# A change to a kernel

A Trainium2 kernel in Tile. Each change is traced through the code before it is run; then its result is given, and at the end why.

## The inputs

From the reference program:

~~~python
D_MODEL = 1024
BATCH = 1
SEQ = 256
DEPTH = 2
GRID_W = 64
CTX_LEN = 256
ATT_HEADS = 8
ATT_KV_HEADS = 2
ATT_HEAD_DIM = 64
ATT_GROUP = ATT_HEADS // ATT_KV_HEADS
WINDOW = 128
ATT_BLOCK = 128
ATT_SPAN = ATT_BLOCK + 2 * WINDOW
ROPE_THETA = 10000.0
ML_HEADS = 4
ML_QK_DIM = 64
ML_V_DIM = 128
ML_CHUNK = 64
ML_CONV = 5
GATE_CAP = 15.0
ATT_WIDTH = ATT_HEADS * ATT_HEAD_DIM
ATT_KV_WIDTH = ATT_KV_HEADS * ATT_HEAD_DIM
ML_QK_WIDTH = ML_HEADS * ML_QK_DIM
ML_WIDTH = ML_HEADS * ML_V_DIM
ML_GATES = 4 * ML_HEADS
MIX_WIDTH = ATT_WIDTH + ML_WIDTH
SPLIT_SIZES = (ATT_WIDTH, ATT_KV_WIDTH, ATT_KV_WIDTH, ML_QK_WIDTH, ML_QK_WIDTH, ML_WIDTH, ML_WIDTH, ML_GATES)
IN_WIDTH = ATT_WIDTH + 2 * ATT_KV_WIDTH + 2 * ML_QK_WIDTH + 2 * ML_WIDTH + ML_GATES
FFN_DIM = 2816
N_EXPERTS = 8
TOP_K = 2
EPS = 1e-6
HEAD_DIM = 64
N_MIX_HEADS = D_MODEL // HEAD_DIM
CONV_WIDTH = D_MODEL // 4
CONV_GROUPS = CONV_WIDTH // HEAD_DIM
RET_HEADS = (N_MIX_HEADS - CONV_GROUPS) // 2
def setup_inputs(seed=0):
    out = dict(first_inputs(seed))
    for name, value in second_inputs(seed + 1).items():
        if name != "x":
            out[name + "_2"] = value
    return out
def setup_inputs(seed=0):
    import zlib
    import numpy as np
    out = dict(_drawn_inputs(seed))
    spreads = {}
    factors = {'norm1_g': 3.488,
     'norm2_g': 3.143,
     'conv_b': 7.092,
     'attn_sink': 8.0,
     'g_att': 5.706,
     'g_ml': 7.583,
     'b_router': 8.0,
     'rel_bias_2': 5.198}
    for name, (base, spread) in spreads.items():
        noise = np.random.default_rng([zlib.crc32(name.encode()), seed]).standard_normal(out[name].shape)
        drawn = base * np.exp(spread * noise) if base else spread * noise
        out[name] = jnp.asarray(drawn.astype(out[name].dtype))
    for name, factor in factors.items():
        out[name] = (out[name] * factor).astype(out[name].dtype)
    return out
~~~

## The kernel

This version passes the check below. Parts that the changes do not touch are left out, as marked.

~~~python
from contextlib import ExitStack, contextmanager
import numpy as np
import concourse.bass as bass
import concourse.tile as tile
from concourse import mybir
from concourse.bass import ds
from concourse._compat import with_exitstack
F32 = mybir.dt.float32
F32R = mybir.dt.float32r
BF = mybir.dt.bfloat16
I32 = mybir.dt.int32
U32 = mybir.dt.uint32
AF = mybir.ActivationFunctionType
ALU = mybir.AluOpType
AX = mybir.AxisListType.X
PSUM = bass.MemoryType.PSUM
D = 1024
KC = 8
S = 256
T = 512
FF = 2816
NFC = FF // 128
NEG = -1.0e30
ALPHA = (2.0 * 2) ** 0.25
# ... lines 25 to 31 stand in the diff
            ("conv_w_2", 12), ("ffn_conv_w_2", 132)]
VEC = {}
_o = 0
for _n, _r in VEC_ROWS:
    VEC[_n] = _o
    _o += _r
NV = _o
CBLOB = {}
_o = 0
for _n, _w in [("ident", 128), ("UO", 256), ("OL", 256), ("MF", 256), ("MB", 256), ("rope_p", 128),
               ("rope_c", 256), ("rope_s", 256), ("iota", 128)]:
    CBLOB[_n] = (_o, _w)
    _o += _w
NCB = _o
NC1 = 384
CBLOB2 = {}
_o = 0
for _n, _w in [("rot_p", 128), ("rot_c", 256), ("rot_s", 256), ("decay", 1536), ("anti", 128),
               ("buck", 384)]:
    CBLOB2[_n] = (_o, _w)
    _o += _w
NCB2 = _o
def constants():
    f = np.float32
    a = np.zeros((128, NCB), f)
    def put(n, v):
        o, w = CBLOB[n]
        a[:v.shape[0], o:o + w] = v
    i = np.arange(128)
    U = (i[:, None] <= i[None, :]).astype(f)
    L = (i[:, None] >= i[None, :]).astype(f)
    one = np.ones((128, 128), f)
    zero = np.zeros((128, 128), f)
    put("ident", np.eye(128, dtype=f))
    put("UO", np.concatenate([U, one], 1))
    put("OL", np.concatenate([one, L], 1))
    put("MF", np.concatenate([np.where(U > 0, f(0), f(NEG)), zero], 1))
    put("MB", np.concatenate([zero, np.where(L > 0, f(0), f(NEG))], 1))
    P = np.zeros((128, 128), f)
    for m in range(128):
        b, d = divmod(m, 32)
        if d < 16:
            P[b * 32 + d + 16, m] = -1
        else:
            P[b * 32 + d - 16, m] = 1
    put("rope_p", P)
    t = np.arange(S)
    inv = (f(10000.0) ** (-np.arange(16, dtype=f) / f(16))).astype(f)
    ang = np.zeros((64, S), f)
    for d in range(64):
        pos = (t // 64 if d < 32 else t % 64).astype(f)
        ang[d] = pos * inv[d % 16]
    ang = np.concatenate([ang, ang], 0)
    put("rope_c", np.cos(ang).astype(f))
    put("rope_s", np.sin(ang).astype(f))
    put("iota", np.broadcast_to(i.astype(f), (128, 128)))
    a2 = np.zeros((128, NCB2), f)
    def put2(n, v):
        o, w = CBLOB2[n]
        a2[:v.shape[0], o:o + w] = v
    P = np.zeros((128, 128), f)
    for m in range(128):
        b, d = divmod(m, 64)
        if d < 32:
            P[b * 64 + d + 32, m] = -1
        else:
            P[b * 64 + d - 32, m] = 1
    put2("rot_p", P)
    inv = (f(10000.0) ** (-np.arange(0, 64, 2, dtype=f) / f(64))).astype(f)
    ang = np.zeros((64, S), f)
    for d in range(64):
        ang[d] = t.astype(f) * inv[d % 32]
    ang = np.concatenate([ang, ang], 0)
    put2("rot_c", np.cos(ang).astype(f))
    put2("rot_s", np.sin(ang).astype(f))
    dec = np.zeros((128, 6, S), f)
    for h in range(6):
        lg = np.log(f(1.0) - f(2.0) ** f(-5.0 - h)).astype(f)
        diff = (t[None, :] - i[:, None]).astype(f)
        dec[:, h] = np.where(diff >= 0, np.exp(np.maximum(diff, 0) * lg), 0).astype(f) * f(0.125)
# ... lines 112 to 175 left out
def tile_kernel(ctx, tc, A, out, dbg=None, stop=None, mark=lambda s: None):
    nc = tc.nc
    V, SC, PE, GP = nc.vector, nc.scalar, nc.tensor, nc.gpsimd
# ... lines 179 to 188 left out
    def bank(tag="A"):
        return ps.tile([128, 512], F32, name="bk" + tag, tag=tag, bufs=NB[tag])
# ... lines 191 to 202 left out
        return vec[:, VEC[n] + j:VEC[n] + j + k]
    ident = C("ident")
    ones = C("UO", 128)
    small = cst.tile([128, 8], F32, name="small")
    for i, e in enumerate(EPS + (4 * EPS[1],)):
        V.memset(small[:, (0, 1, 3)[i]:(0, 1, 3)[i] + 1], e)
    V.memset(small[:, 2:3], 1.0)
    eps6, eps5, one1 = small[:, 0:1], small[:, 1:2], small[:, 2:3]
    rings = [(ring, 3, 8)]
    seq = {"raw": 0, "hl": 0}
    def slot(kind, dt):
        which = 1 if kind == "raw" else 2
        turn = seq[kind] % sum(r[which] for r in rings)
        seq[kind] += 1
        for r in rings:
            if turn < r[which]:
                return r[0].tile([128, 2048 if kind == "raw" else 1024], dt, name=kind, tag=kind, bufs=r[which])
            turn -= r[which]
    def load(name, i, layer=None):
        offs, tot = piece_offsets(name)
        o, n, w = offs[i]
        src = A[name]
        raw = slot("raw", F32)
        base = o + (layer or 0) * tot
        nc.sync.dma_start(raw[:, :n * w], bass.AP(tensor=src.tensor, offset=src.offset + base,
                                                   ap=[[n * w, 128], [1, n * w]]))
        return raw, n, w
    ahead = {}
    def prefetch(name, i, layer=None):
        ahead[name, i, layer] = load(name, i, layer)
    def piece(name, i, layer=None):
        raw, n, w = ahead.pop((name, i, layer), None) or load(name, i, layer)
        g = -(-n // -(-n // (1024 // w)))
        H, L = [], []
        for k in range(0, n, g):
            m = min(g, n - k) * w
            hi, lo = slot("hl", F32R), slot("hl", F32R)
            r = raw[:, k * w:k * w + m]
            SC.copy(hi[:, :m], r)
            V.tensor_sub(lo[:, :m], r, hi[:, :m].bitcast(F32))
            for j in range(0, m, w):
                H.append(hi[:, j:j + w])
                L.append(lo[:, j:j + w])
        return H, L
    def mm3(o, wh, wl, xh, xl, start, stop):
        PE.matmul(o, wh, xh, start=start, stop=False)
        PE.matmul(o, wh, xl, start=False, stop=False)
        PE.matmul(o, wl, xh, start=False, stop=stop)
    def mm3t(o, th, tl, wh, wl, start, stop):
        PE.matmul(o, th, wh, start=start, stop=False)
        PE.matmul(o, th, wl, start=False, stop=False)
        PE.matmul(o, tl, wh, start=False, stop=stop)
    def hilo(hi, lo, src, scale=None):
        SC.copy(hi, src)
        V.tensor_sub(lo, src, hi.bitcast(F32))
    cur = {}
    def t2k(name, dt=F32):
        return cur["w"].tile([128, 512], dt, name=name, tag="t2k", bufs=cur["n2"])
    def t1k(name, dt=F32):
        return cur["w"].tile([128, 256], dt, name=name, tag="t1k", bufs=cur["n1"])
    def big(name, shape=(4, T), dt=F32R):
        return cur["b"].tile([128] + list(shape), dt, name=name, tag="big", bufs=cur["nb"])
    @contextmanager
    def phase(name, nb, n2, n1):
        with tc.tile_pool(name=name, bufs=1, reuse_waits="tile") as p:
            old = dict(cur)
            cur.update(b=p, w=p, nb=nb, n2=n2, n1=n1)
            yield p
            cur.clear()
            cur.update(old)
    condT = cst.tile([128, 2, KC], F32, name="condT")
    SC.activation(condT.rearrange("p a b -> p (a b)"), vec[:, VEC["c"]:VEC["c"] + 16], AF.Silu)
    cond4 = cst.tile([128, KC, 4], F32R, name="cond4")
    cv = condT.rearrange("p a b -> p b a")
    V.tensor_copy(cond4[:, :, 0:2], cv)
    V.tensor_sub(cond4[:, :, 2:4], cv, cond4[:, :, 0:2].bitcast(F32))
    sel = cst.tile([4, 2], F32, name="sel")
    V.tensor_add(sel, C("ident", 0, 2)[0:4], C("ident", 2, 4)[0:4])
    mod = [cst.tile([128, 48, 2], F32, name=f"mod{l}") for l in range(2)]
    turns = []
# ... lines 283 to 289 stand in the diff
            if whole:
                raw, n, w = got
                for kc in range(KC):
                    PE.matmul(p[0:2, :256], condT[:, :, kc], raw[:, kc * w:(kc + 1) * w], start=kc == 0, stop=kc == KC - 1)
                m, sm = 2, ident[0:2, 0:2]
            else:
                wh, wl = got
                for kc in range(KC):
                    PE.matmul(p[0:4, :256], cond4[:, kc, :], wh[kc], start=kc == 0, stop=False)
                    PE.matmul(p[0:4, :256], cond4[:, kc, :], wl[kc], start=False, stop=kc == KC - 1)
                m, sm = 4, sel
            g = ring.tile([4, 256], F32, name="modr", tag="modr", bufs=2)
# ... lines 302 to 319 stand in the diff
        a = cst.tile([128, KC, 2], F32, name=f"A{l}{which}")
        j = 8 if which == 1 else 32
        gv = vcol(g, 8 * l, 8)[:, :, None].to_broadcast([128, KC, 2])
        V.scalar_tensor_tensor(a, mod[l][:, j:j + 8, :], 1.0, gv, op0=ALU.add, op1=ALU.mult)
        return a, mod[l][:, j - 8:j, :]
    def rstd_of(o, p, eps):
        t = rows("sq", o.shape[-1])
        a = SC.activation(o, p, AF.Abs_reciprocal_sqrt, bias=small[:, eps:eps + 1])
        V.scalar_tensor_tensor(t, p, EPS[eps], o, op0=ALU.add, op1=ALU.mult)
        V.scalar_tensor_tensor(t, t, -0.5, o, op0=ALU.mult, op1=ALU.mult)
        return a, V.scalar_tensor_tensor(o, t, 1.5, o, op0=ALU.add, op1=ALU.mult)
    def early_table(src):
        SC.activation(small[:, 4:5], src[:, 0:1], AF.Abs_reciprocal_sqrt, bias=small[:, 0:1])
    def rows(name, N):
        return ring.tile([128, 512], F32, name=name, tag=name, bufs=2 if name == "sq" else 1)[:, :N]
    def act_pair():
        out = []
        for nm in ("acth", "actl"):
            t = [big(nm), big(nm)]
            out.append([t[c // 4][:, c % 4, :] for c in range(KC)])
        return out
    def halves(N):
        return [(s, slice(s * S, (s + 1) * S)) for s in range(N // S)]
    def big8(name, dt=F32):
        t = [big(name, dt=dt), big(name, dt=dt)]
        return [t[c // 4][:, c % 4, :] for c in range(KC)]
    def adaln(N, a=None, b=None, full=None, idle=False):
        xa, seen, P, acc = [], [], [], []
        def chunk(c):
            if a is not None and not xa:
                xa.extend([full[:, c, :] for c in range(KC)] if full is not None else big8("xa"))
            sq = rows("sq" if seen or idle else "rstd", N)
            SC.activation(sq, xT[:, c, :N], AF.Square, scale=1.0 / 32.0)
            if idle:
                if not seen:
                    P.append(bank("T")[:, :N])
                PE.matmul(P[0], ones, sq, start=not seen, stop=len(seen) == KC - 1)
                return seen.append(c)
            if not seen:
                acc.append(sq)
            elif len(seen) < KC - 1:
                V.tensor_add(acc[0], acc[0], sq)
            seen.append(c)
            if len(seen) == KC - 3:
                early_table(sq)
            if len(seen) == KC - 1:
                P.append(bank("T")[:, :N])
                PE.matmul(P[0], ones, acc[0], start=True, stop=False)
            elif len(seen) == KC:
                PE.matmul(P[0], ones, sq, start=False, stop=True)
            for s, h in halves(N) if a is not None else []:
                SC.activation(xa[c][:, h], xT[:, c, h], AF.Copy, scale=a[:, c, s:s + 1])
        def factor():
            r = rows("rstd", N)
            rstd_of(r, P[0], 0)
            return r
        def rest(then=None):
            r = factor()
            hi, lo = (None, None) if full is not None else act_pair()
            for c in range(KC):
                V.tensor_mul(xa[c][:, :N], xa[c][:, :N], r)
                for s, h in halves(N):
                    if full is not None:
                        SC.activation(xa[c][:, h], xa[c][:, h], AF.Identity, bias=b[:, c, s:s + 1])
                        continue
                    SC.activation(hi[c][:, h], xa[c][:, h], AF.Identity, bias=b[:, c, s:s + 1])
                    V.scalar_tensor_tensor(lo[c][:, h], xa[c][:, h], b[:, c, s:s + 1], hi[c][:, h].bitcast(F32),
                                           op0=ALU.add, op1=ALU.subtract)
                if then:
                    then(c)
            return hi, lo
        return chunk, factor, rest
    def residual(l, c, p, N, j):
        for s in range(N // S):
            V.scalar_tensor_tensor(xT[:, c, s * S:(s + 1) * S], p[:, s * S:(s + 1) * S], mod[l][:, j + c, s:s + 1],
                                   xT[:, c, s * S:(s + 1) * S], op0=ALU.mult, op1=ALU.add)
    def gemm_fm(wh, wl, j, hi, lo, t0, N, p=None, start=True, stop=True, k0=0):
        if p is None:
            p = bank()[:, :N]
        n = len(wh)
# ... lines 400 to 403 left out
    def runner():
        flight = []
        def run(units, jobs):
# ... lines 407 to 414 left out
            total = sum(c for c, _ in flat)
            done = 0
            for k, u in enumerate(units):
# ... lines 418 to 421 left out
                while flat and (flat[0][0] == 0 or done * len(units) < (k + 1) * total):
                    c, f = flat.pop(0)
# ... lines 424 to 426 left out
    def token_mixing(l, last, hi, lo, after):
        NX = S if last else T
        mx = cur["b"]
        if True:
# ... lines 431 to 460 left out
            for t in range(4):
                SC.copy(vtok[:, t, :], pv[t][:, :128])
                V.tensor_add(gsm[:, t, :], pv[t][:, 128:144], bg)
                SC.copy(vm[:, t, 0, 0:128], pv[t][:, 144:272])
                SC.copy(vm[:, t, 1, 0:56], pv[t][:, 272:328])
# ... lines 466 to 506 left out
            def conv_chunk(c, p, streams):
# ... lines 508 to 510 left out
                SC.copy(ci[:, n0:n0 + ns, 2:258], p.rearrange("p (s t) -> p s t", t=S))
# ... lines 512 to 521 left out
            def mlstm_head(st, h):
                W, qx = [], []
                c, b = h // 2, slice(64 * (h % 2), 64 * (h % 2) + 64)
# ... lines 525 to 586 left out
            V.tensor_copy(identb, ident)
            V.tensor_copy(wmb[:, 0, :], MB[:, 128:256])
            V.tensor_copy(wmb[:, 1, :], MF[:, 0:128])
            def attend(g, qt, st):
# ... lines 591 to 597 left out
                def unit(t, i):
# ... lines 599 to 613 left out
                    def turned():
                        pt = bank("T")
                        for k in range(nk):
                            PE.transpose(pt[:, k * 128:(k + 1) * 128], hold["P"][:, k * 128:(k + 1) * 128], ident)
                        PT = hold["PT"] = t2k("PT")
                        (SC.copy if g or i % 2 else V.tensor_copy)(PT[:, :NK], pt[:, :NK])
# ... lines 620 to 639 left out
            def values(t, w):
# ... lines 641 to 644 left out
                SC.copy(vm[:, t, 1, 56:128], p[:, :72])
                SC.copy(vm[:, t, 2:4, 0:128], p[:, 72:].rearrange("p (h d) -> p h d", d=128))
            def queries(qt, j, w):
# ... lines 648 to 651 left out
                for s in range(2):
                    b = slice(64 * s, 64 * s + 64)
                    o = slice(64 - 64 * s, 128 - 64 * s)
                    q = qt[:, 2 * j + s, :]
                    SC.copy(q[b, :NX], qf[b, :NX])
# ... lines 657 to 669 left out
            def state():
                ktk = bank()
                for c in range(2):
                    for t in range(2):
                        PE.transpose(ktk[:, t * 256 + c * 128:t * 256 + c * 128 + 128], qk[:, 2 + c, 1, t * 128:(t + 1) * 128], ident)
                kw = [t2k("kw").rearrange("p (t e) -> p t e", t=2) for _ in range(2)]
# ... lines 676 to 680 left out
                for c in range(2):
# ... lines 682 to 688 left out
                    SC.copy(CA[:, c], p[:, :258].rearrange("p (d e) -> p d e", d=2))
# ... lines 690 to 696 left out
            SC.copy(kf, p)
            rope(kf[:, :S], kf[:, :S])
            for g in range(2):
                b = slice(64 * g, 64 * g + 64)
                o = slice(64 - 64 * g, 128 - 64 * g)
                SC.copy(K1[g][b, :], kf[b, :])
                V.tensor_sub(K2[g][b, :], kf[b, :], K1[g][b, :].bitcast(F32))
                SC.copy(K1[g][o, :], kf[b, :])
# ... lines 705 to 710 left out
            sts = (0,) if last else (1, 0)
# ... lines 712 to 715 left out
            for j in range(2):
                conv_chunk(j, gemm_fm(*w, j, hi, lo, 0, NX), (0,) if last else (0, 1))
# ... lines 718 to 722 left out
            mods = [mod_piece(*todo.pop(0)) for _ in range(FE[l])]
# ... lines 724 to 726 left out
            def finish(st, ml_part):
                tt = slice(2 * st, 2 * st + 2)
                cols = slice(st * S, st * S + S)
# ... lines 730 to 744 left out
                def turn(c):
                    p = bank("T")
                    for t in range(2):
                        src = att if c < 4 else hml
                        PE.transpose(p[:, t * 128:(t + 1) * 128], src[:, 2 * st + t, (c % 4) * 128:(c % 4 + 1) * 128], ident)
# ... lines 750 to 775 left out
            run([(None, None, state)] + units + [(None,) * 3] * 2, jg[:1] + mods[:1] + jg[1:] + mods[1:] +
                [(2,) + mod_piece(*todo.pop(0), True)[1:] for _ in range(len(todo) if last else 0)])
            mark(f"mix{l}.fin")
            dump(f"att{l}", att)
            dump(f"hml{l}", hml)
            for fs in late:
                for f in fs:
                    if f:
                        f()
        mark(f"mix{l}.w_out")
        turn_mods()
        for i, n in ((0, 2), (2, 1), (3, 1)):
            w = [piece("w_out", i + j, l) for j in range(n)]
            P = [bank2()[:, :NX] for _ in range(2 * n)]
            for k in (4, 0):
                for c in range(2 * n):
                    wh, wl = w[c // 2]
                    gemm_fm(wh[k:k + 4], wl[k:k + 4], c % 2, mh, ml, 0, NX, P[c], k == 4, k == 0, k)
                    if k == 0:
                        residual(l, 2 * i + c, P[c], NX, 16)
                        after(2 * i + c)
    gh = cst.tile([128, 8], F32, name="gh")
    V.tensor_scalar(gh, vcol("g_ml", 0, 8), 0.5, None, op0=ALU.mult)
    todo += [(l, i) for l in range(2) for i in range(24)]
    mark("mix0.ada")
    with phase("main", 10, 5, 3):
        for i in range(4):
            nc.sync.dma_start(xT[:, 2 * i:2 * i + 2, :], A["xT"][:, 2 * i:2 * i + 2, :])
        for i in range(3):
            prefetch("w_mod", i, 0)
        chunk, factor, _ = adaln(T)
        for c in range(KC):
            chunk(c)
        r = factor()
        xn = big8("xn")
        fill(8)
        for c in range(KC):
            V.tensor_mul(xn[c], xT[:, c, :], r)
        nc.sync.dma_start(cb[:, NC1:], A["consts"][:, NC1:])
        a, b = mod_scale(0, 1, "norm1_g")
        hi, lo = act_pair()
        for c in range(KC):
            h = t2k("h")
            for s, q in halves(T):
                SC.activation(hi[c][:, q], xn[c][:, q], AF.Identity, scale=a[:, c, s:s + 1], bias=b[:, c, s:s + 1])
                if s:
                    SC.activation(h[:, q], xn[c][:, q], AF.Identity, scale=a[:, c, s:s + 1], bias=b[:, c, s:s + 1])
                else:
                    V.tensor_scalar(h[:, q], xn[c][:, q], a[:, c, s:s + 1], b[:, c, s:s + 1], op0=ALU.mult, op1=ALU.add)
            V.tensor_sub(lo[c], h, hi[c].bitcast(F32))
        nxt = []
        def after(c):
            if not nxt:
                nxt.extend(adaln(T, *mod_scale(0, 2, "norm2_g")))
            nxt[0](c)
        token_mixing(0, False, hi, lo, after)
        dump("x1", xT)
        if stop == "mix0":
            return
        mark("ffn0")
        fill(FB, True)
        hi, lo = nxt[2]()
        for k0, n in ((0, 8), (8, 8), (16, 6)):
            G = []
            for i in range(k0 // 2, (k0 + n) // 2):
                w = [piece("ffn_w1", i), piece("ffn_w3", i)]
                if i == 0:
                    P4 = [bank2() for _ in range(4)]
                    for kc in range(KC):
                        for m in range(4):
                            wh, wl = w[m // 2]
                            gemm_fm(wh[kc:kc + 1], wl[kc:kc + 1], m % 2, hi, lo, 0, T, P4[m], kc == 0, kc == KC - 1, kc)
                sl = []
                for j in range(2):
                    p = P4[j] if i == 0 else gemm_fm(*w[0], j, hi, lo, 0, T, bank2())
                    s = t2k("sil")
                    SC.activation(s, p, AF.Silu)
                    sl.append(s)
                g = big("G")
                for j in range(2):
                    p = P4[2 + j] if i == 0 else gemm_fm(*w[1], j, hi, lo, 0, T, bank2())
# ... lines 857 to 863 stand in the diff
                wh, wl = piece("ffn_w2", (0 if k0 == 0 else 4 if k0 == 8 else 8) + c)
                for j in range(2):
                    p = bank2()
                    for kc in range(n):
                        mm3(p, wh[kc][:, j * 128:(j + 1) * 128], wl[kc][:, j * 128:(j + 1) * 128],
                            G[kc][0], G[kc][1], kc == 0, kc == n - 1)
                    residual(0, 2 * c + j, p, T, 40)
                    if k0 == 16:
                        nxt[0](2 * c + j)
        dump("x2", xT)
        if stop == "ffn0":
            return
        mark("mix1.ada")
        fill(FC, True)
        hi, lo = nxt[2]()
        nxt = []
        def after(c):
            if not nxt:
                nxt.extend(adaln(S, *mod_scale(1, 2, "norm2_g"), xT[:, :, S:]))
            nxt[0](c)
        token_mixing(1, True, hi, lo, after)
    dump("x3", xT)
    if stop == "mix1":
        return
    mark("moe.route")
    mpx = ExitStack()
    with phase("moe", 0, 3, 0) as mp:
        htk = mp.tile([128, 2, 2, D], F32R, name="htk")
        cmb = mp.tile([128, 2, 8], F32, name="cmb")
        sel8 = mp.tile([128, 2, 8], F32, name="sel8")
        rank = mp.tile([128, 2, 8], F32, name="rank")
        cnt = mp.tile([128, 8], F32, name="cnt")
        cmax = mp.tile([1, 1], I32, name="cmax")
        ring2 = mpx.enter_context(tc.tile_pool(name="ring2", bufs=1))
        rings.append((ring2,) + R2)
        rp = mp
        h32 = accY = xT[:, :, S:]
        wr = rp.tile([128, KC, 8], F32, name="wr")
        br = rp.tile([128, 8], F32, name="br")
        GP.dma_start(wr, A["w_router"].rearrange("(k p) e -> p k e", p=128))
        GP.dma_start(br, bass.AP(tensor=A["b_router"].tensor, offset=A["b_router"].offset, ap=[[0, 128], [1, 8]]))
        for i in range(NPRE):
            prefetch("exp_w13", i, 0)
        pl = [bank("S") for _ in range(2)]
        tk = []
        def ready(c):
            if c % 4 == 0:
                tk[:] = [bank() for _ in range(2)]
            for t in range(2):
                h = h32[:, c, t * 128:(t + 1) * 128]
                PE.matmul(pl[t][:, :8], h, wr[:, c, :], start=c == 0, stop=c == KC - 1)
                PE.transpose(tk[t][:, c % 4 * 128:(c % 4 + 1) * 128], h, ident)
                if c % 4 == 3:
                    q = slice(c // 4 * 512, (c // 4 + 1) * 512)
                    SC.copy(htk[:, 0, t, q], tk[t])
                    V.tensor_sub(htk[:, 1, t, q], tk[t], htk[:, 0, t, q].bitcast(F32))
        nxt[2](ready)
        lg, m8 = [rp.tile([128, 2, 8], F32, name=n) for n in ("lg", "m8")]
        i8 = rp.tile([128, 2, 8], U32, name="i8")
        for t in range(2):
            V.tensor_add(lg[:, t, :], pl[t][:, :8], br)
            V.max(m8[:, t, :], lg[:, t, :])
            V.max_index(i8[:, t, :], m8[:, t, :], lg[:, t, :])
        f8 = rp.tile([128, 2, 2], F32, name="f8")
        V.tensor_copy(f8, i8[:, :, 0:2])
        o1, o2 = [rp.tile([128, 2, 8], F32, name=n) for n in ("o1", "o2")]
        for t in range(2):
            V.tensor_scalar(o1[:, t, :], C("iota", 0, 8), f8[:, t, 0:1], None, op0=ALU.is_equal)
            V.tensor_scalar(o2[:, t, :], C("iota", 0, 8), f8[:, t, 1:2], None, op0=ALU.is_equal)
        V.tensor_add(sel8, o1, o2)
        p = bank("T")
        PE.matmul(p[:, 0:8], C("UO", 0, 128), sel8[:, 0, :], start=True, stop=True)
        PE.matmul(p[:, 8:16], ones, sel8[:, 0, :], start=True, stop=False)
        PE.matmul(p[:, 8:16], C("UO", 0, 128), sel8[:, 1, :], start=False, stop=True)
        V.tensor_sub(rank, p[:, :16].rearrange("p (t e) -> p t e", t=2), sel8)
        def choice():
            e2 = rp.tile([128, 2], F32, name="e2")
            w2 = rp.tile([128, 2, 2], F32, name="w2")
            V.tensor_sub(e2, m8[:, :, 1], m8[:, :, 0])
            SC.activation(e2, e2, AF.Exp)
            V.tensor_scalar(w2[:, :, 0], e2, 1.0, None, op0=ALU.add)
            V.reciprocal(w2[:, :, 0], w2[:, :, 0])
            V.tensor_mul(w2[:, :, 1], e2, w2[:, :, 0])
            for t in range(2):
                V.tensor_scalar(o1[:, t, :], o1[:, t, :], w2[:, t, 0:1], None, op0=ALU.mult)
                V.scalar_tensor_tensor(cmb[:, t, :], o2[:, t, :], w2[:, t, 1:2], o1[:, t, :], op0=ALU.mult, op1=ALU.add)
            p = bank("T")
            PE.matmul(p[:, 0:8], ones, sel8[:, 0, :], start=True, stop=False)
            PE.matmul(p[:, 0:8], ones, sel8[:, 1, :], start=False, stop=True)
            cm = rp.tile([1, 1], F32, name="cm")
            V.tensor_reduce(cm, p[0:1, :8], axis=AX, op=ALU.max)
            V.tensor_copy(cmax, cm)
        nxt = adaln(S, idle=True)
        def gather(e):
            O = mp.tile([128, 2, 2, 128], F32R, name="O", bufs=1)
            for j in range(2):
                for t in range(2):
                    V.tensor_scalar(O[:, t, j, :], C("iota"), rank[:, t, e + j:e + j + 1], sel8[:, t, e + j:e + j + 1],
                                    op0=ALU.is_equal, op1=ALU.mult)
            hg = [mp.tile([128, KC, 2, 128], F32R, name=f"hg{v}", tag=f"hg{v}", bufs=1) for v in range(2)]
            for d in range(KC):
                p = bank("T")
                for v in range(2):
                    for t in range(2):
                        PE.matmul(p[:, v * 256:(v + 1) * 256], htk[:, v, t, d * 128:(d + 1) * 128],
                                  O[:, t].rearrange("p j s -> p (j s)"), start=t == 0, stop=t == 1)
                for v in range(2):
                    SC.copy(hg[v][:, d].rearrange("p j s -> p (j s)"), p[:, v * 256:(v + 1) * 256])
            return O, hg
        def scatter(e, yh, yl, OT):
            for q in range(4):
                p = bank("T")
                for d in range(2):
                    dd = 2 * q + d
                    o = p[:, d * 256:(d + 1) * 256]
                    PE.matmul(o, yh[:, dd * 128:(dd + 1) * 128], OT, start=True, stop=False)
                    PE.matmul(o, yl[:, dd * 128:(dd + 1) * 128], OT, start=False, stop=True)
                ay = accY[:, 2 * q:2 * q + 2, :]
                pa = p.rearrange("p (a b) -> p a b", a=2)
                if e == 0:
                    SC.copy(ay, pa)
                elif e < 7:
                    V.tensor_add(ay, ay, pa)
                for d in range(2 if e == 7 else 0):
                    given(2 * q + d, pa[:, d, :])
                    nxt[0](2 * q + d)
        def given(c, y):
            V.scalar_tensor_tensor(xT[:, c, :S], y, mod[1][:, 40 + c, 0:1], xT[:, c, :S], op0=ALU.mult, op1=ALU.add)
        nx, back = gather(0), None
        choice()
        dump("rank", rank)
        dump("cmb", cmb)
        for e in range(8):
            mark(f"moe.{e}")
            j = e % 2
            O, hg = nx
            p = bank("T")
            for t in range(2):
                PE.matmul(p[:, 0:1], O[:, t, j, :].bitcast(F32), cmb[:, t, e:e + 1], start=t == 0, stop=t == 1)
            ws = mp.tile([128, 1], F32, name="ws", bufs=2)
            V.tensor_copy(ws, p[:, 0:1])
            p = bank("T")
            for t in range(2):
                PE.transpose(p[:, t * 128:(t + 1) * 128], O[:, t, j, :].bitcast(F32), ident)
            OT = mp.tile([128, S], F32R, name="OT", bufs=2)
            SC.copy(OT, p[:, :S])
            GT = []
            for i in range(11):
                p = bank()
                for k in range(2):
                    wh, wl = piece("exp_w13", 2 * i + k, e)
                    for kc in range(4):
                        mm3t(p, hg[0][:, 4 * k + kc, j, :], hg[1][:, 4 * k + kc, j, :], wh[kc], wl[kc],
                             k == 0 and kc == 0, k == 1 and kc == 3)
                s = mp.tile([128, 256], F32, name="s", bufs=2)
                SC.activation(s, p[:, :256], AF.Silu)
                g = mp.tile([128, 256], F32, name="g", bufs=2)
                V.tensor_mul(g, s, p[:, 256:])
                pt = bank("T")
                for c in range(2):
                    PE.transpose(pt[:, c * 128:(c + 1) * 128], g[:, c * 128:(c + 1) * 128], ident)
                gh_ = mp.tile([128, 256], F32R, name="gh", bufs=12)
                gl_ = mp.tile([128, 256], F32R, name="gl", bufs=12)
                hilo(gh_, gl_, pt[:, :256])
                GT.append((gh_, gl_))
                if i == ISC and back:
                    scatter(*back)
                if i == 10 and e == 7:
                    early_table(s)
            yb = [bank("S"), bank("S")]
            for i in range(11):
                if i == IGA and e == 1:
                    for k in range(i, i + NPRE):
                        prefetch("exp_w2", k, e)
                    nmax = nc.values_load(cmax[0:1, 0:1], min_val=0, max_val=256)
                    with tc.If(nmax > 128):
                        with tc.For_i(0, 8, 1) as ev:
                            overflow(tc, mp, bank, A, ev, rank, sel8, cmb, htk, accY, C, ident)
                if i == IGA and j == 1 and e < 7:
                    nx = gather(e + 1)
                if i == IGA and e == 7:
                    for c in range(KC):
                        given(c, accY[:, c, :])
                wh, wl = piece("exp_w2", i, e)
                for c in range(2):
                    gh_, gl_ = GT[i][0][:, c * 128:(c + 1) * 128], GT[i][1][:, c * 128:(c + 1) * 128]
                    for q in range(2):
                        mm3t(yb[q], gh_, gl_, wh[c][:, q * 512:(q + 1) * 512], wl[c][:, q * 512:(q + 1) * 512],
                             i == 0 and c == 0, i == 10 and c == 1)
            yh = mp.tile([128, D], F32R, name="yh")
            yl = mp.tile([128, D], F32R, name="yl")
            w = 512 if e < 7 else 256
            for q in range(0, D, w):
                sl, y = slice(q, q + w), yb[q // 512][:, q % 512:q % 512 + w]
                SC.activation(yh[:, sl], y, AF.Copy, scale=ws)
                V.scalar_tensor_tensor(yl[:, sl], y, ws, yh[:, sl].bitcast(F32), op0=ALU.mult, op1=ALU.subtract)
            back = (e, yh, yl, OT)
        scatter(*back)
        mark("moe.end")
        rings.pop()
        mpx.close()
        dump("accY", accY)
    dump("x4", xT)
    if stop == "moe":
        return
    mark("b2.pre")
    b2 = ctx.enter_context(tc.tile_pool(name="b2", bufs=1))
    cb2 = b2.tile([128, NCB2], F32, name="cb2")
    GP.dma_start(cb2, A["consts2"])
    bias = b2.tile([128, 6, 384], F32, name="bias")
    cur.update(b=b2, w=b2, nb=4, n2=6, n1=NT1)
    def C2(n):
        o, w = CBLOB2[n]
        return cb2[:, o:o + w]
    def pair8():
        hi = b2.tile([128, KC, S], F32R, name="ph", tag="ph", bufs=2)
        lo = b2.tile([128, KC, S], F32R, name="pl", tag="pl", bufs=2)
# ... lines 1081 to 1088 left out
    def position_bias():
# ... lines 1090 to 1101 left out
        def spread(h):
# ... lines 1103 to 1105 left out
            SC.copy(bias[:, h, 0:128], p[:, 128:256])
        return rows_of, spread
    def layernorm(l, which, final=False):
# ... lines 1109 to 1146 left out
        def rest():
# ... lines 1148 to 1156 left out
            with tc.issue_after(anchor[1].ins):
# ... lines 1158 to 1175 left out
    def mixer(l, hi, lo, after):
        with tc.tile_pool(name=f"hm{l}", bufs=1, reuse_waits="tile") as mx:
# ... lines 1178 to 1180 left out
            def tok(P2, t3, w, k, t):
# ... lines 1182 to 1184 left out
                if kc == KC - 1:
                    SC.copy(t3[:, t, :], P2[t])
# ... lines 1187 to 1195 left out
            def flush():
                while pend:
                    pend.pop(0)()
# ... lines 1199 to 1211 left out
            def rotated(dst):
                def f(j, p):
                    t, k = dst[j]
                    s = t1k("rs")
                    SC.copy(s, p)
# ... lines 1217 to 1235 left out
            def conv_c(j, p):
                SC.copy(cc[:, j, :], p)
# ... lines 1238 to 1252 left out
            def pv(o, W, v, h):
                e = slice(64 * h, 64 * h + 64)
# ... lines 1255 to 1257 left out
            def retention(h):
                c, b = h // 2, slice(64 * (h % 2), 64 * (h % 2) + 64)
# ... lines 1260 to 1287 left out
            def moba(h):
                c, b = h // 2, slice(64 * (h % 2), 64 * (h % 2) + 64)
# ... lines 1290 to 1307 left out
                def turned():
                    pt = bank("T")
                    for k in range(3):
                        PE.transpose(pt[:, k * 128:(k + 1) * 128], hold["P"][:, k * 128:(k + 1) * 128], ident)
                    PT = hold["PT"] = t2k("PT")
                    SC.copy(PT[:, :384], pt[:, :384])
# ... lines 1314 to 1325 left out
            def turn(y, c):
                p = bank("T")
                for t in range(2):
                    PE.transpose(p[:, t * 128:(t + 1) * 128], y[:, t, c * 128:(c + 1) * 128], ident)
# ... lines 1330 to 1336 left out
            P2 = [bank2()[:, :384] for _ in range(2)]
# ... lines 1338 to 1346 left out
            def tok_step(k, t):
                if not PV:
                    PV.extend(bank()[:, :384] for _ in range(2))
# ... lines 1350 to 1360 left out
            T = lambda y, c: (None, None, lambda: turn(y, c))
# ... lines 1362 to 1365 left out
            for i, n in ((0, 2), (2, 1), (3, 1)):
                w = [piece("w_out_2", i + j, l) for j in range(n)]
                P = [bank2()[:, :S] for _ in range(2 * n)]
                for k0, k1 in ((0, 4), (6, 8), (4, 6)) if i == 0 else ((0, 4), (4, 8)):
                    for c in range(2 * n):
                        wh, wl = w[c // 2]
                        last = k0 == 4
                        gemm_fm(wh[k0:k1], wl[k0:k1], c % 2, mh, ml, 0, S, P[c], k0 == 0, last, k0)
                        if last:
# ... lines 1375 to 1377 left out
    def conv_ffn(l, hi, lo, after):
        with tc.tile_pool(name=f"cf{l}", bufs=1, reuse_waits="tile") as fp:
# ... lines 1380 to 1384 left out
            for i in range(11):
                w = [piece("w_up_2", 2 * i, l)]
                if i == 0:
                    with tc.issue_after(anchor[0].ins), tc.issue_after(anchor[1].ins):
                        w.append(piece("w_up_2", 1, l))
                    P = [bank2()[:, :S] for _ in range(4)]
# ... lines 1391 to 1401 left out
                if i:
                    SC.copy(a[:, :, 2:], p.rearrange("p (j t) -> p j t", j=2))
                for j in range(0 if i else 2):
                    SC.copy(a[:, j, 2:], P[j])
# ... lines 1406 to 1430 left out
            for c in range(4):
                P2 = [bank2()[:, :S] for _ in range(2)]
# ... lines 1433 to 1457 left out
def overflow(tc, mp, bank, A, ev, rank, sel8, cmb, htk, accY, C, ident):
    nc = tc.nc
    V, SC, PE = nc.vector, nc.scalar, nc.tensor
# ... lines 1461 to 1470 left out
    O = O4[:, 0:2, :]
# ... lines 1472 to 1480 left out
    for t in range(2):
        PE.transpose(p[:, t * 128:(t + 1) * 128], O[:, t, :], ident)
    V.tensor_copy(OT, p[:, :S])
    hg = tile_of("yl", (KC, 128))
    for d in range(KC):
        p = bank("T")
        n = 0
        for v in range(2):
            for t in range(2):
                PE.matmul(p[:, :128], htk[:, v, t, d * 128:(d + 1) * 128].bitcast(F32), O[:, t, :],
                          start=n == 0, stop=n == 3)
                n += 1
        V.tensor_copy(hg[:, d, :], p[:, :128])
# ... lines 1494 to 1501 left out
    gT = [g8[:, k, :] for k in range(8)] + [tile_of("g", (256,), 2) for _ in range(2)] + \
        [O4[:, 2:4, :].rearrange("p a b -> p (a b)")]
    for i in range(11):
        pp = bank()
        for k in range(2):
            w = load("exp_w13", 2 * i + k)
            for kc in range(4):
                PE.matmul(pp, hg[:, 4 * k + kc, :], w[:, kc, :], start=k == 0 and kc == 0, stop=k == 1 and kc == 3)
# ... lines 1510 to 1513 left out
        for c in range(2):
            PE.transpose(pt[:, c * 128:(c + 1) * 128], s[:, c * 128:(c + 1) * 128], ident)
# ... lines 1516 to 1533 left out
def arrays_of(inputs):
    f = {k: np.asarray(v) for k, v in inputs.items()}
    a = {}
    a["vecs"] = np.ascontiguousarray(np.concatenate([f[n].reshape(-1, 128) for n, _ in VEC_ROWS], 0).T)
# ... lines 1538 to 1565 left out
~~~

## The check

Each version is built for the chip and then run in the instruction-level simulator with its race detector on. The run must end, and the outputs must be finite and agree with the reference within bounds. A version can fail by a data race, a semaphore race, a deadlock, NaN or inf, wrong values, a read of memory that it has not written, or a refusal by the build. The simulator fills memory that was never written with NaN and refuses most reads of bytes that still belong to an earlier tile. Tile gives a tile its slot at its first write; tiles of one tag take their slots in the order in which the code first writes them, while other ready work may be reordered; a deadlock over slots is found when the kernel is built. The race detector takes semaphore waits and drains, with what follows from them, as order. Queue order serves between TensorE's matmuls and transposes, except in the row-tile case below; on another engine it does not order a compute instruction's write after an earlier compute instruction's read, whatever the distance. It also counts as data races, when nothing orders them, two engines on one PSUM bank and 32-partition quadrant, reads included; two matmuls from different row tiles of one tiling mode into one bank and quadrant; and two Pool instructions in which different Q7 cores both read or both write the same 16 partitions, the cores being counted from each operand's start partition. A wait on an engine's compute instruction covers its earlier compute instructions. Most reads of SBUF or PSUM bytes last written under another tensor's name are refused, padding included.

## Change 1, to the kernel above

~~~diff
--- before.py
+++ after.py
@@ -25,7 +25,7 @@
 EPS = (1e-6, 1e-5)
 NPRE, R2, ISC, IGA = 6, (3, 3), 2, 3
 NT1, KG, NZ = 8, 1, 2
-FB, FC, FD, FE = 2, 2, (0, 1, 1, 1, 1, 1, 1, 1, 1, 1, 1), (12, 10)
+FB, FC, FD, FE = 2, 2, (2, 2, 2, 2, 2, 2, 2, 2, 2, 2, 2), (8, 2)
 VEC_ROWS = [("c", 8), ("c_ctx", 8), ("norm1_g", 16), ("norm2_g", 16), ("final_g", 8), ("b_mod", 96),
             ("conv_w", 40), ("conv_b", 8), ("g_att", 8), ("g_ml", 8),
             ("ln1_g_2", 16), ("ln1_b_2", 16), ("ln2_g_2", 16), ("ln2_b_2", 16),
@@ -283,7 +283,7 @@
     def turn_mods():
         while turns:
             turns.pop(0)()
-    def mod_piece(l, i, whole=False):
+    def mod_piece(l, i, whole=False, prompt=True):
         got = []
         def products():
             p = bank()
@@ -302,18 +302,20 @@
             SC.copy(g[0:m], p[0:m, :256])
             turn_mods()
             def turn():
-                p2 = bank("T")
+                p2 = p[:, 256:260] if prompt else bank("T")
                 for j in range(2):
                     PE.matmul(p2[:, 2 * j:2 * j + 2], g[0:m, j * 128:(j + 1) * 128], sm, start=True, stop=True)
                 bm = vcol("b_mod", 48 * l + 2 * i, 2)
                 V.tensor_add(mod[l][:, 2 * i:2 * i + 2, :], p2[:, 0:4].rearrange("p (a b) -> p a b", b=2),
                              bm[:, :, None].to_broadcast([128, 2, 2]))
             turns.append(turn)
+            if prompt:
+                turn_mods()
         return 1, lambda: got.extend(load("w_mod", i, l) if whole else piece("w_mod", i, l)), products
     todo = []
-    def fill(n, whole=False):
+    def fill(n, whole=False, prompt=True):
         for j in range(min(n, len(todo))):
-            for f in mod_piece(*todo.pop(0), whole)[1:]:
+            for f in mod_piece(*todo.pop(0), whole, prompt)[1:]:
                 f()
     def mod_scale(l, which, g):
         turn_mods()
@@ -857,7 +859,7 @@
                     V.tensor_mul(sl[j], sl[j], p)
                     hilo(g[:, 2 * j, :], g[:, 2 * j + 1, :], sl[j])
                     G.append((g[:, 2 * j, :], g[:, 2 * j + 1, :]))
-                fill(FD[i])
+                fill(FD[i], False, False)
             if k0 == 16:
                 nxt = adaln(T, *mod_scale(1, 1, "norm1_g"))
             for c in range(4):
~~~

### Trace

1. The diff, hunk by hunk.
 - Constants: `FD` goes from `(0, 1, ..., 1)` (sum 10) to eleven 2s (sum 22). `FE` goes from `(12, 10)` to `(8, 2)`. Both count how many entries of `todo` are consumed at given places, so they decide when columns of `mod[0]` and `mod[1]` get written.
 - `mod_piece` signature: new argument `prompt=True`.
 - `turn()` in `mod_piece`: the destination is `p[:, 256:260]` of the piece's own tag "A" bank when prompt, else a tag "T" bank as before. When prompt, `turn_mods()` runs right after the append.
 - `fill`: new argument `prompt=True`, handed on to `mod_piece`.
 - The ffn0 call becomes `fill(FD[i], False, False)`: split weights, deferred turn.

2. The new PSUM operand. `p = bank()` is [128, 512] F32, one 2 KiB bank. The products write `p[0:2, :256]` or `p[0:4, :256]`; `p2` is columns 256 to 259, inside the bank. Does `start=True` on `p2` harm the products? The Trainium skill's PSUM page says that such a matmul clears the written bits of the whole bank over the quadrants it writes, not the data. The group in columns 0 to 255 has had its last matmul by then, and nothing adds to it later. For j = 0 the columns are 256:258, for j = 1 they are 258:260; the second clear drops the bits of the first pair, but each pair is a single closed matmul. The data stands.

3. Is the bank reused under two engines at once? `SC.copy(g[0:m], p[0:m, :256])` reads the bank, then PE writes `p2`, with `g` as its stationary operand. The PE write depends on that copy through `g`, and `V.tensor_add` depends on the `p2` matmuls. The copy, the matmuls and the add therefore form one chain, and Tile's bank tracker covers the same tile besides. `tensor_add` has one PSUM input; the other, `bm`, is SBUF. Operands are legal: `g[0:m, ...]` and `sm` both start at partition 0 with m rows. No collision here.

4. Order of the queue `turns`. In a prompt piece, `turn_mods()` first empties older turns, then the own turn is appended and run at once. In a deferred piece the turn stays until the next products call or `mod_scale`. Tag "modr" has two buffers: piece k+1's `g` is written before turn k reads its `g`, so two are live, which two slots hold. A mixed sequence (deferred ffn0 pieces, then prompt `fill(FC, True)`) is closed by `mod_scale`, which begins with `turn_mods()`.

5. Now the counts. `todo += [(l, i) for l in range(2) for i in range(24)]` gives 48 entries. Entry (l, i) writes `mod[l][:, 2 * i:2 * i + 2, :]`. First trip: `fill(8)` runs (0,0) to (0,7), columns 0 to 15. `mod_scale(0, 1, ...)` reads `mod[0][:, 8:16]` and `mod[0][:, 0:8]`. All written.

6. Then `token_mixing(0, False, ...)`. `mods = [mod_piece(*todo.pop(0)) for _ in range(FE[l])]` was 12 entries, (0,8) to (0,19), columns 16 to 39. It is now 8 entries, (0,8) to (0,15), columns 16 to 31. The printed extra list `range(len(todo) if last else 0)` is empty because `last` is False.

7. What does the end of that function need? The `w_out` loop calls `residual(0, c, ..., 16)`, columns 16 to 23: entries (0,8) to (0,11), present. Then `after(0)` runs `adaln(T, *mod_scale(0, 2, "norm2_g"))`. With which = 2, j = 32: `V.scalar_tensor_tensor(a, mod[l][:, j:j + 8, :], ...)` reads columns 32 to 39, and the bias is `mod[l][:, 24:32, :]`. Columns 24 to 31 come from entries (0,12) to (0,15), present. Columns 32 to 39 come from (0,16) to (0,19).

8. Are (0,16) to (0,19) written anywhere earlier? The next consumer in program order is `fill(FB, True)`, after `token_mixing` has returned, with entries (0,16) and (0,17). Then the ffn loop's `fill(FD[0], False, False)` takes (0,18) and (0,19). Both follow the read. `turn_mods()` in `mod_scale` only finishes turns whose products were already issued, so it cannot supply them.

9. Could a left-out line consume four more? The passing counts argue against it: 8 + 12 = 20 entries is exactly what `mod_scale(0, 2)` needs; 20 + 2 + 10 = 32 is exactly what `mod_scale(1, 1)` needs; 32 + 2 + 10 = 44 is exactly what `mod_scale(1, 2)` needs, leaving 4. The unprinted lines stay unseen, but nothing printed fills the gap.

10. Does reordering rescue it? Tile takes dependencies from the order in which the code traces instructions. The later writes of columns 32 to 39 are writes after a read, and must follow that read. `mod0` is a tile of the `cst` pool under its own name, and the only printed writer of it is `turn`. So its columns 32 to 39 are never written at that point.

11. The remaining counts. New totals: 8 + 8 + 2 + 22 = 40 before `mod_scale(1, 1)`, which needs 32. The first ffn residual group (k0 = 0, i = 0 to 3) has 18 + 8 = 26 entries issued and at least 25 turned; columns 40 to 47 need 24. Then 40 + 2 + 2 = 44, which is what `mod_scale(1, 2)` needs, as before. The later totals hold; only layer 0's norm2 scale is short.

12. Weighing. The PSUM reuse and the prompt turn close under steps 2 to 4. The certain fault is the vector instruction in `mod_scale(0, 2)` reading four pieces' worth (eight columns) of `mod[0]` before any write, on every schedule. The memory there is fresh, so the values are the NaN fill; if that is reported through its result it would show as NaN in `a` and then `xa`. The root, and the first event met, is the unwritten read. The forecast is a failure by reading memory never written, with NaN on the way as the nearest alternative label.

Verdict before the run: it reads memory that it has not written, or goes out of bounds (chance of passing: 3 in 100).

### Result

The version read memory that it had not written, or went out of bounds.

~~~text
RuntimeError: Attempt to read data for sbuf tensor mod0_83 (id: 13) accessed memory that's uninitialized
~~~

## Trying a fix

Step 7 of the trace, with step 8, found this fault: `mod0_83` is `mod[0]`. `FE[0] = 8` ends at entry (0,15), so 32 of its 48 columns are written, and `mod_scale(0, 2, "norm2_g")` reads columns 32 to 39, which need entries (0,16) to (0,19).

~~~diff
--- before.py
+++ after.py
@@ -26,5 +26,5 @@
 NPRE, R2, ISC, IGA = 6, (3, 3), 2, 3
 NT1, KG, NZ = 8, 1, 2
-FB, FC, FD, FE = 2, 2, (2, 2, 2, 2, 2, 2, 2, 2, 2, 2, 2), (8, 2)
+FB, FC, FD, FE = 2, 2, (0, 0, 2, 2, 2, 2, 2, 2, 2, 2, 2), (12, 2)
 VEC_ROWS = [("c", 8), ("c_ctx", 8), ("norm1_g", 16), ("norm2_g", 16), ("final_g", 8), ("b_mod", 96),
             ("conv_w", 40), ("conv_b", 8), ("g_att", 8), ("g_ml", 8),
~~~

Now 8 + 12 = 20 entries precede the norm2 read. `FD` sums to 18, giving 40 before `mod_scale(1, 1)` and then the 44 that `mod_scale(1, 2)` needs; four stay for the last mixer, as in the change. The first ffn residual has 26 issued and 25 turned, and needs 24. The main risk is that `FE[1] = 2` makes layer 1's other jobs in `run` come later relative to its units, which rests on left-out lines. Chance of passing: 78 in 100.

The patched version passed the check.

The run confirms that 20 entries before `mod_scale(0, 2, "norm2_g")` suffice; the patched version was not run on a chip. It cures the fault, keeping `FE[1]`, the deferred ffn0 turns and the prompt ones. It gives up the smaller `FE[0]` and four of the 22 ffn0 pieces; by the count `FE[0] = 12` alone supplies the missing entries and the `FD` cut only keeps the later totals, but neither edit was run alone. Raising `fill(8)` to `fill(12)` would also give 20 entries by count; it was not run. The forecast's risk about job timing rested on left-out lines.

## Why change 1 failed

The rule is in the check's statement: a version fails by a read of memory that it has not written. The order in which the code issues the instructions decides which access comes first, since a later write to the same bytes must wait for the read. `turn_mods()` can flush only turns already appended, so it adds no entry. Before the change `FE[0]` = 12 protected the norm2 read. A chip would be harmed too, because the code would scale norm2 by whatever those bytes held.

The trace in hindsight. Steps 5 to 8 hold and decided it. Step 9 leaned on left-out lines; it recounts correctly (20, 32 and 44 entries), and the failing run shows that no unseen line filled the gap. Step 12 left NaN as an alternative; the simulator stopped at the read itself. The patched version keeps the prompt turn in columns 256 to 259 of the product bank and passed, so the run agrees with steps 2 to 4 for the simulator, though no run tested that hunk alone. No second fault showed.

To carry over. When a change retunes how many queued pieces run at each point, count for every reader, here each `mod_scale`, `residual` and `given`, whether the entries consumed, with their turns run, before it in code order cover the columns it reads (`mod_scale` flushes pending turns first, `residual` and `given` do not); a correct total at a later point does not help an earlier reader.
